# A change to a kernel

A Trainium2 kernel in Tile. Each change is traced through the code before it is run; then its result is given, and at the end why.

## The inputs

From the reference program:

~~~python
D_MODEL = 1024
BATCH = 1
SEQ = 1024
DEPTH = 2
CHUNK = 64
Q_BLOCK = 128
A_WIDTH = D_MODEL // 2
CONV_WIDTH = 31
B_WIDTH = D_MODEL // 2
LRU_BLOCKS = 8
LRU_BLOCK_DIM = B_WIDTH // LRU_BLOCKS
LRU_CONV_WIDTH = 4
LRU_C = 8.0
IN_WIDTH = 2 * A_WIDTH + 2 * B_WIDTH
DIFF_HEADS = D_MODEL // 128
DIFF_HEAD_DIM = 64
DIFF_V_DIM = 2 * DIFF_HEAD_DIM
QK_WIDTH = DIFF_HEADS * 2 * DIFF_HEAD_DIM
V_WIDTH = DIFF_HEADS * DIFF_V_DIM
ROPE_THETA = 10000.0
D_FF = ((8 * D_MODEL // 3 + 255) // 256) * 256
LN_EPS = 1e-5
DN_ALPHA = (2 * DEPTH) ** 0.25
DN_BETA = (8 * DEPTH) ** -0.25
N_EVEN = (DEPTH + 1) // 2
N_ODD = DEPTH // 2
NEG_INF = -1e30
DEPTH_2 = 1
N_MLSTM_HEADS = 4
MLSTM_WIDTH = D_MODEL // 2
V_HEAD_DIM = MLSTM_WIDTH // N_MLSTM_HEADS
QK_HEAD_DIM = V_HEAD_DIM // 2
QK_WIDTH_2 = N_MLSTM_HEADS * QK_HEAD_DIM
N_GATES = 4 * N_MLSTM_HEADS
CHUNK_2 = 128
N_FOURIER_GROUPS = 4
FOURIER_WIDTH = D_MODEL - MLSTM_WIDTH
FOURIER_GROUP_DIM = FOURIER_WIDTH // N_FOURIER_GROUPS
def setup_inputs(seed=0):
    out = dict(first_inputs(seed))
    for name, value in second_inputs(seed + 1).items():
        if name != "x":
            out[name + "_2"] = value
    return out
def setup_inputs(seed=0):
    import zlib
    import numpy as np
    out = dict(_drawn_inputs(seed))
    spreads = {}
    factors = {'even_cnorm_b': 3.012, 'even_b_a': 33.071, 'even_b_x': 8.0, 'odd_subln_g': 3.354}
    for name, (base, spread) in spreads.items():
        noise = np.random.default_rng([zlib.crc32(name.encode()), seed]).standard_normal(out[name].shape)
        drawn = base * np.exp(spread * noise) if base else spread * noise
        out[name] = __import__('jax').numpy.asarray(drawn.astype(out[name].dtype))
    for name, factor in factors.items():
        out[name] = (out[name] * factor).astype(out[name].dtype)
    return out
~~~

## The kernel

This version passes the check below. Parts that the changes do not touch are left out, as marked.

~~~python
import math
from contextlib import ExitStack
import numpy as np
import concourse.bass as bass
import concourse.tile as tile
from concourse import mybir
from concourse.masks import make_identity
F32 = mybir.dt.float32
F32R = mybir.dt.float32r
BF16 = mybir.dt.bfloat16
AF = mybir.ActivationFunctionType
ALU = mybir.AluOpType
AX = mybir.AxisListType
P = 128
S = 1024
D = 1024
KT = D // P
NTT = S // P
H512 = 512
EPS = 1e-5
DN_ALPHA = 4.0 ** 0.25
ALPHA2 = 2.0 ** 0.25
LAMBDA_INIT = 0.8 - 0.6 * math.exp(-0.3)
NF1 = 2816 // P
NF2 = 4096 // P
NEG = -1.0e30
LATE = 0
L2 = 2
DV = 1
LEAD = 2
FA, FB, FC = (4, 4, 3, 3, 3, 3, 2, 2), (4, 4, 4, 4, 1, 2, 2, 2), (2, 2, 2, 2, 1, 1, 1, 1)
ND2 = (2,) * 8
# ... lines 33 to 38 stand in the diff
LE, LO = 2, 2
LV, LF, TV, TF = 6, 4, 5, 3
COLS = {}
_n = 0
for _name, _w in (
    ("b_in", 16), ("conv_w", 124), ("conv_b", 4), ("cnorm_g", 4), ("cnorm_b", 4),
    ("lconv_w", 16), ("lconv_b", 4), ("b_a", 4), ("b_x", 4), ("lam", 4),
    ("subln_g", 1), ("b_ff1", 32), ("norm_w", 4), ("lqk", 4),
    ("c", 8), ("b_ada", 16), ("mix_g0", 8), ("mix_b0", 8), ("ffn_g0", 8), ("ffn_b0", 8), ("mix_g1", 8),
    ("mix_b1", 8),
):
    COLS[_name] = _n
    _n += _w
NCOL = _n
ROWS = ["mix_g0", "mix_b0", "ffn_g0", "ffn_b0", "mix_g1", "mix_b1", "ffn_g1", "ffn_b1",
        "ln1_g", "ln1_b", "ln2_g", "ln2_b", "b_ff2", "b_gate"] + [f"ada{m}" for m in range(6)]
def half(h):
    return slice(h * H512, (h + 1) * H512)
def blk(i):
    return slice(i * P, (i + 1) * P)
class Feat:
    def __init__(self, net):
        self.net, self.halves = net, [None, None]
    def __getitem__(self, h):
        if self.halves[h] is None:
            self.halves[h] = self.net.x16("xh"), self.net.x16("xl")
        return self.halves[h]
    def rows(self, k, i):
        hi, lo = self[i // 4]
        return hi[:, k, blk(i % 4)], lo[:, k, blk(i % 4)]
class Net:
    def __init__(self, ctx, tc, A):
        self.tc, self.nc, self.A = tc, tc.nc, A
        self.n = 0
        self.moments, self.sums = {}, {}
# ... lines 74 to 92 left out
    def name(self, s):
        self.n += 1
        return f"{s}_{self.n}"
    def c(self, name, i=0):
        k = COLS[name] + i
        return self.col[:, k:k + 1]
    def u(self, name, shape=(P, D), dt=F32):
        return self.up.tile(list(shape), dt, tag="u", name=self.name(name))
    def x16(self, name, shape=(P, KT, H512), dt=F32R):
        return self.xp.tile(list(shape), dt, tag="x", name=self.name(name))
    def small(self, name, w):
        return self.mp.tile([P, w], F32, tag=f"s{w}", name=self.name(name), bufs=16 if w <= 2 else (6 if w <= 8 else (2 if w > 16 else 1)))
    def tmp(self, name, bufs=3):
        return self.mp.tile([P, H512], F32, tag="t512", name=self.name(name), bufs=bufs)
    def pa(self, name):
        return self.psa.tile([P, H512], F32, tag="a", name=self.name(name))
    def pb(self, name):
        return self.psb.tile([P, D], F32, tag="b", name=self.name(name))
    def split(self, hi, lo, src):
        self.nc.scalar.copy(hi, src)
        self.nc.vector.tensor_sub(lo, src, hi.bitcast(F32))
    def raw(self, src, shape=(P, D)):
# ... lines 115 to 117 left out
    def wpair(self, r, shape=(P, D), pool=False):
# ... lines 119 to 123 left out
        self.split(hi, lo, r)
        return hi, lo
    def weight(self, src, shape=(P, KT, P), pool=False):
        return self.wpair(self.raw(src, shape), shape, pool)
    def mm3(self, out, l, r, first, last):
        mm = self.nc.tensor.matmul
        mm(out, l[0], r[0], start=first, stop=False)
        mm(out, l[0], r[1], start=False, stop=False)
        mm(out, l[1], r[0], start=False, stop=last)
    def feat_steps(self, out, w, x, h):
        for k in range(KT):
            self.mm3(out, (w[0][:, k, :], w[1][:, k, :]),
                     (x[h][0][:, k, :], x[h][1][:, k, :]), k == 0, k == KT - 1)
            if k % 2:
                yield
    def feat(self, out, w, x, h):
        for _ in self.feat_steps(out, w, x, h):
            pass
    def gb(self, g, b):
        t = []
        for n in (g, b):
            r = ROWS.index(n)
            t.append(self.u("gb"))
            self.nc.sync.dma_start(t[-1], self.A["rows"][r:r + 1, :].to_broadcast([P, D]))
        return t
    def rsqrt(self, out, var, scale, eps):
        nc = self.nc
        nc.gpsimd.tensor_scalar(out, var, scale, eps, op0=ALU.mult, op1=ALU.add)
        nc.gpsimd.tensor_tensor(out, out, self.mhalf[:, :out.shape[-1]], op=ALU.pow)
    def stats(self, t, n):
        nc = self.nc
        parts = (n + H512 - 1) // H512
        st = self.mp.tile([P, parts, 6], F32, tag=f"bn{parts}", name=self.name("st"), bufs=6)
        for j in range(parts):
            nc.vector.bn_stats(st[:, j, :], t[:, j * H512:min(n, (j + 1) * H512)])
        mv = self.small("mv", 2)
        nc.vector.bn_aggr(mv, st)
        rs = self.small("rs", 1)
        self.rsqrt(rs, mv[:, 1:2], 1.0, EPS)
        return mv, rs
    def sum_of(self, t):
        a = self.sums[id(t)] = self.small("sum", 1)
        return a
    def ln_stats(self, t):
        a = self.sums.pop(id(t), None)
        if a is None:
            mv, rs = self.stats(t, D)
            self.moments[id(t)] = mv[:, 0:1], rs, 1.0
            return
        nc = self.nc
        nm, sq, rs = self.small("nm", 1), self.small("sq", 1), self.small("rs", 1)
        (nc.vector if NMV else nc.gpsimd).tensor_scalar(nm, a, -1.0 / D, None, op0=ALU.mult)
        junk = self.mp.tile([P, D], BF16, tag="t512", name=self.name("junk"), bufs=3)
        nc.scalar.activation(junk, t, AF.Square, bias=nm, accum_out=sq)
        self.rsqrt(rs, sq, 1.0 / D, EPS)
        self.moments[id(t)] = nm, rs, -1.0
    def ln_apply(self, t, gb=None, eng=None, out=None, acc=False, on_dve=False):
        nc = self.nc
        o = t if out is None else out
        mu, rs, sign = self.moments.pop(id(t))
        if gb is not None and eng is None:
            nc.vector.scalar_tensor_tensor(o, t, mu, gb[0], op0=ALU.subtract if sign > 0 else ALU.add, op1=ALU.mult)
            nc.vector.scalar_tensor_tensor(o, o, rs, gb[1], op0=ALU.mult, op1=ALU.add,
                                           accum_out=self.sum_of(o) if acc else None)
        elif on_dve:
            nc.vector.tensor_scalar(o, t, mu, rs, op0=ALU.subtract if sign > 0 else ALU.add, op1=ALU.mult)
        else:
            nm = self.small("nm", 1)
            nc.gpsimd.tensor_scalar(nm, mu, -sign, rs, op0=ALU.mult, op1=ALU.mult)
            nc.scalar.activation(o, t, AF.Identity, bias=nm, scale=rs)
            if gb is not None:
                eng[0].tensor_mul(o, o, gb[0])
                eng[1].tensor_add(o, o, gb[1])
    def pipe(self, stages, tiles=range(NTT)):
        n = len(tiles)
        for t in range(n + max(lag for lag, _ in stages)):
            for lag, f in stages:
                if 0 <= t - lag < n:
                    f(tiles[t - lag])
    def to_feat(self, t, i, x, g=None, b=None, nd=4, small=False):
        nc = self.nc
        if small:
            ps = [self.pa("tr") for _ in range(2)]
            pk = [ps[k // 4][:, blk(k % 4)] for k in range(KT)]
        else:
            p = self.pb("tr")
            pk = [p[:, blk(k)] for k in range(KT)]
        for k in range(KT):
            nc.tensor.transpose(pk[k], t[:, blk(k)], self.ident)
        if g is not None:
            f = self.u("f", (P, KT, P))
            for k in range(KT):
                if k < nd:
                    nc.vector.tensor_scalar(f[:, k, :], pk[k], g[:, k:k + 1], b[:, k:k + 1],
                                            op0=ALU.mult, op1=ALU.add)
                else:
                    nc.scalar.activation(f[:, k, :], pk[k], AF.Identity, bias=b[:, k:k + 1],
                                         scale=g[:, k:k + 1])
# ... lines 222 to 224 left out
        self.split(hi[:, :, blk(i % 4)], lo[:, :, blk(i % 4)], f)
# ... lines 226 to 228 left out
    def load_w_out(self, src, k0):
        w = self.x16("woh", (P, 4, D)), self.x16("wol", (P, 4, D))
        for k in range(4):
            r = self.raw(src[:, k0 + k, :])
            self.split(w[0][:, k, :], w[1][:, k, :], r)
        return w
    def y_tile(self):
        y = self.u("y", (P, 2, 4, P), F32R)
        return y[:, 0], y[:, 1]
    def rows_half(self, p, y, w, h, first=True):
        for k in range(4):
            self.mm3(p, (y[0][:, k, :], y[1][:, k, :]),
                     (w[0][:, k, half(h)], w[1][:, k, half(h)]), first and k == 0, k == 3)
    def rows_out(self, y, w):
        p = self.pb("yo")
        for h in range(2):
            self.rows_half(p[:, half(h)], y, w, h)
        return p
    def softplus_small(self, out, y, w, z):
# ... lines 248 to 253 left out
        for d in (15, 13, 11, 9, 7, 5, 3):
            nc.vector.scalar_tensor_tensor(out, out, 1.0 / d, w, op0=ALU.add, op1=ALU.mult)
        nc.vector.scalar_tensor_tensor(out, out, 1.0, z, op0=ALU.add, op1=ALU.mult)
        nc.vector.tensor_scalar_mul(out, out, 2.0)
    def mixer_even(self, xr, xn, start):
        nc, A = self.nc, self.A
        x = Feat(self)
        w0 = []
        for h in range(2):
            w0.append(self.weight(A["w_in0"][4 - 4 * h]))
            for k in range(0, KT, 2):
                r = self.raw(A["xT"][h, :, k:k + 2, :], (P, 2, H512))
                self.split(x[h][0][:, k:k + 2, :], x[h][1][:, k:k + 2, :], r)
        ab = self.small("ab", 4)
        y = self.small("y", 4)
        sp = self.small("sp", 4)
# ... lines 270 to 273 left out
        ev = self.small("ev", 4)
        nc.gpsimd.memset(ev, math.e)
        nc.gpsimd.tensor_tensor(y, ev, ab, op=ALU.pow)
        w2 = self.small("w2", 4)
        self.softplus_small(sp, y, w2, self.small("z", 4))
        nc.vector.tensor_scalar(ab, lam, -1.0, 0.0, op0=ALU.mult, op1=ALU.max)
# ... lines 280 to 283 left out
        def proj(t, evac):
            w = self.weight(A["w_in0"][t])
            for h in range(2):
                p = self.pa("pi")
                self.feat(p, w, x, h)
                evac(p, h)
        ga = [self.u("ga") for _ in range(4)]
        co = [self.u("co") for _ in range(4)]
        wg = self.u("wg", (P, 8, P))
        nc.sync.dma_start(wg, A["w_gates"])
        recs = {}
        def a_proj(c):
            g = ga[c]
            def gate(p, h):
                nc.scalar.activation(g[:, half(h)], p, AF.Sigmoid, bias=self.c("b_in", 4 + c))
# ... lines 299 to 380 left out
        ys, st = {}, {}
        norm, feat = self.mixer_end(xr, xn, "mix_g0", "mix_b0")
        def prep0(i):
# ... lines 384 to 386 left out
            mv, rs = self.stats(p, H512)
            t = st[i] = self.tmp("t")
            nc.vector.tensor_scalar(t, p, mv[:, 0:1], rs, op0=ALU.subtract, op1=ALU.mult)
        def prep1(i):
# ... lines 391 to 394 left out
            for c in range(4):
                nc.scalar.activation(t[:, blk(c)], p[:, blk(c)], AF.Silu, scale=self.c("cnorm_g", c),
                                     bias=self.c("cnorm_b", c))
# ... lines 398 to 416 left out
        more = lambda i: start() if i == NTT - 1 else None
        self.pipe(pre + [(0, lambda i: feat(i - 4)), (LE, prod_a), (LE + ME[0], more), (LE + ME[1], more),
                         (LE + ME[2], more), (LE + 1, norm), (LE + 2, feat)], range(4, 8))
    def mixer_end(self, xr, xn, g, b):
# ... lines 421 to 423 left out
        def feat(i):
            self.to_feat(xr[i], i, xn, self.cols(g), self.cols(b), small=TSM)
# ... lines 426 to 434 left out
        for j, (hh, hl) in enumerate(hs):
# ... lines 436 to 444 left out
    def run_ffn(self, nf, front, down_weight, add, stages, tail, side=None, begin=None, ahead=(), late=LATE):
# ... lines 446 to 492 left out
    def ffn(self, x, xr, layer, stages, tail, side=None):
        nc, A = self.nc, self.A
        wgu, wdn = A[f"w_gu{layer}"], A[f"w_dn{layer}"]
        done = [False] * NTT
        def front(f):
            wg = self.weight(wgu[f, :, 0])
            wu = self.weight(wgu[f, :, 1])
            hh, hl = self.u("hh", dt=F32R), self.u("hl", dt=F32R)
# ... lines 501 to 517 left out
    def tail(self, xr, g, b, after):
# ... lines 519 to 523 left out
        def feat(i):
            if i == 0:
                st["gb"] = self.gb(g, b)
            self.to_feat(xr[i], i, x, self.cols(g), self.cols(b), small=TS0)
            self.nc.vector.tensor_mul(xr[i], xr[i], st["gb"][0])
            self.nc.vector.tensor_add(xr[i], xr[i], st["gb"][1])
        return [(TV, lambda i: after(i, x)), (TF, feat), (1, norm)], x
    def odd_start(self):
        nc, A = self.nc, self.A
        self.spill = self.dram.tile([S, D], F32, name="spill")
        c0 = COLS["lqk"]
        pr = self.small("pr", 2)
# ... lines 536 to 539 left out
        es = self.small("es", 2)
# ... lines 541 to 543 left out
        nc.gpsimd.tensor_tensor(ex, ev, es, op=ALU.pow)
# ... lines 545 to 568 left out
    def mixer_odd(self, x, xr, xn, start):
        nc, A = self.nc, self.A
# ... lines 571 to 576 left out
        def qk(hd):
            sq = [self.u("sq", dt=F32R) for _ in range(2)]
            hh = [self.u("kh", dt=F32R) for _ in range(2)]
            kl = self.u("kl", dt=F32R)
            qkt[hd] = sq, hh, kl
            ws = {}
# ... lines 583 to 585 left out
            for which, h in order:
# ... lines 587 to 589 left out
                scale = 1.0 if which else 0.125
# ... lines 591 to 618 left out
        def scores(hd, i):
            sq, hh, kl = qkt[hd]
            n = P * (i + 1)
            pm, l = [], self.small("l", 2)
# ... lines 623 to 643 left out
        def trans(hd, i):
            pm, r = stage[hd, i]
# ... lines 646 to 655 left out
        def pv(hd, i):
# ... lines 657 to 669 left out
            rs = self.small("rs", 1)
# ... lines 671 to 677 left out
        def heads4(i, h0):
# ... lines 679 to 685 left out
            p3 = pt.rearrange("p (k t) -> p k t", k=4)
# ... lines 687 to 709 left out
        for _ in qk(0):
# ... lines 711 to 743 left out
        for _ in last:
            pass
        norm, feat = self.mixer_end(xr, xn, "mix_g1", "mix_b1")
        more = lambda i: start() if i == NTT - 1 else None
        self.pipe([(0, lambda i: heads4(i, 4)), (LO + MO[0], more), (LO + 2, feat), (LO + 1, norm), (LO, o_prod),
                   (LO + MO[1], more), (LO + MO[2], more)])
    def ada(self):
        nc, A = self.nc, self.A
        self.mod = self.cst.tile([P, 16], F32, name="mod")
        self.modd = self.dram.tile([6, D], F32, name="modd")
# ... lines 754 to 756 left out
        for m in range(6):
            acc = self.u("acc")
            for k in range(KT):
                yield
                r = self.raw(A["w_ada"][m, :, k, :])
                if k == 0:
                    nc.vector.tensor_scalar_mul(acc, r, ca[:, 0:1])
                else:
                    nc.vector.scalar_tensor_tensor(acc, r, ca[:, k:k + 1], acc, op0=ALU.mult, op1=ALU.add)
            yield
            add = 1.0 if m in (1, 2, 4, 5) else 0.0
            if m < 2:
                p = self.pa("pm")
                for j in range(KT):
                    nc.tensor.matmul(p[:, j:j + 1], acc[:, blk(j)], self.ones[:, 0:1], start=True, stop=True)
# ... lines 772 to 774 left out
            else:
                p = self.pb("pm")
                for h in range(2):
                    nc.tensor.matmul(p[:, half(h)], self.ones, acc[:, half(h)], start=True, stop=True)
                r = self.rp.tile([P, D], F32, tag="raw", name=self.name("raw"))
                k = ROWS.index(f"ada{m}")
                nc.sync.dma_start(r[0:1, :], A["rows"][k:k + 1, :])
                nc.vector.scalar_tensor_tensor(r[0:1, :], p[0:1, :], add, r[0:1, :], op0=ALU.add, op1=ALU.add)
                nc.sync.dma_start(self.modd[m:m + 1, :], r[0:1, :])
    def mod_row(self, m):
        r = self.u("mrow")
        self.nc.sync.dma_start(r, self.modd[m:m + 1, :].to_broadcast([P, D]))
        return r
    def b2_tail(self, xr):
        nc, A = self.nc, self.A
        self.spill2 = self.dram.tile([S, D], F32, name="spill2")
        st, x = {}, Feat(self)
        def norm1(i):
            if i == 0:
                st["gb"] = self.gb("ffn_g1", "ffn_b1")
            self.ln_apply(xr[i], st["gb"], acc=True)
            nc.sync.dma_start(self.spill2[blk(i), :], xr[i])
        def norm2(i):
            self.ln_apply(xr[i], on_dve=N2)
        def feat(i):
            if i == 0:
                st["w"] = self.v2_weights(0)
                self.v1 = []
            self.to_feat(xr[i], i, x, self.mod[:, 8:16], self.mod[:, 0:8], ND2[i], TS)
        def vals(i):
            self.v2_tile(x, st["w"], i, 0)
        stats = lambda i: self.ln_stats(xr[i])
        return [(1, stats), (L2, stats), (LV, vals), (LF, feat), (1, norm1), (L2, norm2)], x
    def v2_weights(self, q):
        return [self.weight(self.A["w_v2"][q, :, 4 * j:4 * j + 4, :], (P, 4, 2 * P)) for j in range(2)]
    def v2_tile(self, x, w, i, q):
        p = self.pa("pv")
        for k in range(KT):
            self.mm3(p[:, :256], x.rows(k, i),
                     (w[k // 4][0][:, k % 4, :], w[k // 4][1][:, k % 4, :]), k == 0, k == KT - 1)
        h = 0
        while h < 2:
            n = 4 * i + 2 * q + h
            run = min(2 - h, 7 - n % 7)
            if n // 7 == len(self.v1):
                t = self.u("v1", (P, 7, P + 1))
                self.nc.gpsimd.memset(t[:, :, P:P + 1], 1.0)
                self.v1.append(t)
# ... lines 823 to 825 left out
    def block2_mix(self, x):
        nc, A = self.nc, self.A
        spill, v1 = self.spill2, self.v1
        ogd = self.dram.tile([4, P, S], F32, name="ogd")
        zd = self.dram.tile([4, P, S], F32, name="zd")
        yfd = self.dram.tile([4, P, S], F32, name="yfd")
# ... lines 832 to 835 left out
        w = self.weight(A["w_g2"], (P, KT, 40))
        for h in range(2):
            p = self.pa("pg")
            for k in range(KT):
                self.mm3(p[0:40, :], (w[0][:, k, :], w[1][:, k, :]),
                         (x[h][0][:, k, :], x[h][1][:, k, :]), k == 0, k == KT - 1)
            nc.scalar.copy(gr[0:40, half(h)], p[0:40, :])
# ... lines 843 to 847 left out
        def s64():
            k = next(n64)
            return gt_[:, k // 2, 64 * (k % 2):64 * (k % 2) + 64]
        g0 = self.small("g0", 16)
        r13 = ROWS.index("b_gate")
        nc.sync.dma_start(g0, A["rows"][r13:r13 + 1, 0:16].to_broadcast([P, 16]))
        pt = self.pa("pt")
        for i in range(NTT):
            nc.tensor.transpose(pt[:, 40 * i:40 * i + 40], gr[0:40, blk(i)], self.ident[0:40, 0:40])
        p3 = pt[:, 0:320].rearrange("p (t g) -> p t g", g=40)
        gi, gf, ex, y, lw, sp, gz = (s64() for _ in range(7))
        nc.vector.tensor_tensor(f3(gi), p3[:, :, 0:8], g0[:, 0:8].unsqueeze(1).to_broadcast([P, 8, 8]), op=ALU.add)
        nc.vector.tensor_tensor(f3(gf), p3[:, :, 32:40], g0[:, 8:16].unsqueeze(1).to_broadcast([P, 8, 8]), op=ALU.add)
# ... lines 861 to 872 left out
        for src, dst in ((gf, RF), (gi, RI)):
            zf, zb = s64(), s64()
            nc.gpsimd.memset(zf, 0.0)
            nc.gpsimd.memset(zb, 0.0)
            nc.gpsimd.tensor_copy(f3(zf)[:, :, 0:4], f3(src)[:, :, 0:4])
            nc.gpsimd.tensor_copy(f3(zb)[:, :, 4:8], f3(src)[:, :, 4:8])
            p = self.pb("pz")
            for c in range(8):
                nc.tensor.matmul(p[0:8, blk(c)], f3(zf)[:, c, :], self.ident, start=True, stop=False)
                nc.tensor.matmul(p[0:8, blk(c)], f3(zb)[:, 7 - c, :], jrev, start=False, stop=True)
            nc.scalar.copy(dst[0:8, :], p[0:8, :])
# ... lines 884 to 889 left out
        pm, pw = self.u("pm", dt=F32R), self.u("pw", dt=F32R)
        for t in (pm, pw):
            nc.gpsimd.memset(t[0:40, :].bitcast(F32), 0.0)
        dec = self.small("dec", 8)
        nc.gpsimd.memset(ST, 0.0)
        nc.vector.tensor_tensor_scan(B[0:8, :], mk[0:8, :], RF[0:8, :], 0.0, op0=ALU.mult, op1=ALU.add)
# ... lines 896 to 899 left out
        mp = self.small("mprev", 8)
        nc.vector.memset(mp[0:8, 0:1], 0.0)
        nc.vector.tensor_add(mp[0:8, 1:8].unsqueeze(2), ch(M)[:, 0:7, P - 1:P], ch(B)[:, 0:7, P - 1:P])
        nc.vector.tensor_sub(ch(RF), mp[0:8, :].unsqueeze(2).to_broadcast([8, 8, P]), ch(M))
        nc.scalar.activation(RF[0:8, :], RF[0:8, :], AF.Exp)
        for t, src, sign in ((pw, RF, 1.0), (pm, M, -1.0)):
            nc.scalar.mul(t[0:8, :], src[0:8, :], sign)
            nc.vector.scalar_tensor_tensor(t[32:40, :], src[0:8, :], sign, t[0:8, :].bitcast(F32),
                                           op0=ALU.mult, op1=ALU.subtract)
            nc.vector.tensor_copy(t[64:104, :], t[0:40, ::-1])
        nc.vector.tensor_add(B[0:8, :], B[0:8, :], M[0:8, :])
        nc.scalar.activation(ST[32:40, :], B[0:8, :], AF.Exp, scale=-1.0)
        nc.vector.tensor_sub(ch(RI), ch(ST), ch(M)[:, :, P - 1:P].to_broadcast([8, 8, P]))
        nc.scalar.activation(ST[64:72, :], RI[0:8, :], AF.Exp)
        nc.vector.tensor_sub(mp[0:8, :].unsqueeze(2), mp[0:8, :].unsqueeze(2), ch(M)[:, :, P - 1:P])
# ... lines 915 to 917 left out
        TM = [self.u("TM", (P, 8, P)) for _ in range(2)]
        sm, sw = self.u("sm", (P, 8, P), F32R), self.u("sw", (P, 4, P), F32R)
        cm = self.u("cm")
        def proj_steps(t, evac):
            w = self.weight(A["w_in2"][t])
            for h in range(2):
                p = self.pa("pi")
                self.feat(p, w, x, h)
                evac(p, h)
                yield
        def proj(t, evac):
            for _ in proj_steps(t, evac):
                pass
        kq = [self.u("kq") for _ in range(4)]
        kT, qT = kq[:2], kq[2:]
        def kq_proj(t):
            proj(t, lambda p, h: nc.scalar.mul(kq[t][:, half(h)], p, 0.125 if t >= 2 else 1.0))
# ... lines 935 to 937 left out
        for t in (sm, sw):
            nc.gpsimd.memset(t[0:40].bitcast(F32), 0.0)
        for o in (0, 32):
            i8 = self.ident[o:o + 8, o:o + 8].unsqueeze(2)
            nc.vector.tensor_copy(sm[o:o + 8], i8.to_broadcast([8, 8, P]))
# ... lines 943 to 945 left out
        for t in (sm, sw):
            nc.vector.tensor_copy(t[64:104], t[0:40])
        mask = cm[:, 0:256].rearrange("p (d t) -> p d t", d=2)
        nc.sync.dma_start(mask, A["mask"])
        nc.sync.dma_start(cm[:, 256:512].rearrange("p (a b) -> p a b", a=2), A["dft_c"])
        CC, SS = cm[:, 256:384], cm[:, 384:512]
        z3 = cm[:, 512:1024].rearrange("p (g t) -> p g t", g=4)
        nc.gpsimd.memset(z3, 0.0)
        kq_proj(2)
        for src, t in ((ST, TM[0]), (STr, TM[1])):
            p = self.pb("ptm")
            for j in range(8):
                nc.tensor.transpose(p[:, blk(j)], src[:, blk(j)], self.ident)
            nc.scalar.copy(t, p.rearrange("p (j g) -> p j g", g=P))
        tm = lambda d, j, q, r: TM[d][:, j, 32 * q + r:32 * q + r + 1]
        kq_proj(3)
        pd = self.pa("pd")
        dcol = self.small("dcol", 32)
# ... lines 964 to 967 left out
        for pr in range(2):
            p = self.pb("pk")
            for j in range(8):
                nc.tensor.transpose(p[:, blk(j)], kT[pr][:, blk(j)], self.ident)
            t = self.u("ktok", (P, 8, P))
            nc.scalar.copy(t, p.rearrange("p (j g) -> p j g", g=P))
            ktok.append(t)
        for g in range(4):
            d, pr = g // 2, g % 2
            rows = slice(64 * d, 64 * d + 40)
            p = self.pb("pw")
            for h in range(2):
                nc.tensor.matmul(p[:, half(h)], sw[rows, g, :], pw[rows, half(h)], start=True, stop=True)
            t = self.u("qs")
            nc.vector.tensor_mul(t, p, qT[pr])
            qs.append(t)
        C = [self.u("C", (P, 7, P + 1)) for _ in range(4)]
        def states():
            for c in range(7):
                for g in range(4):
                    d, pr = g // 2, g % 2
                    cs = C[g]
                    j = 7 - c if d else c
                    p = self.pb("pc")[:, 0:H512]
                    kw = self.small("kw", P)
                    for e in range(2):
                        r = 2 * g + e
                        nc.vector.tensor_scalar(kw[:, 64 * e:64 * e + 64], ktok[pr][:, j, 64 * e:64 * e + 64],
                                                tm(d, j, 2, r), None, op0=ALU.mult)
                        nc.tensor.matmul(p[64 * e:64 * e + 64, 0:P + 1], kw[:, 64 * e:64 * e + 64],
                                         vv(j, 2 * pr + e), start=True, stop=True)
                    if c == 0:
                        nc.scalar.copy(cs[:, 0, :], p[:, 0:P + 1])
                    else:
                        nc.vector.scalar_tensor_tensor(cs[:, c, :], cs[:, c - 1, :],
                                                       dcol[:, 8 * g + c:8 * g + c + 1],
                                                       p[:, 0:P + 1], op0=ALU.mult, op1=ALU.add)
                    yield
        zs = self.small("zs", 8)
        def feats():
            for g in range(4):
                def evz(p, h):
                    z = self.tmp("z")
# ... lines 1011 to 1069 stand in the diff
                        if d == 0:
                            nc.vector.tensor_scalar_mul(o, p3[:, e, 0:P], dn[:, e:e + 1])
                        else:
# ... lines 1073 to 1078 stand in the diff
                    p = self.pa("pu")
                    for g in range(4):
                        last = not (a == 1 and q == 0)
                        nc.tensor.matmul(p[:, blk(g)], zz[g][:, a, blk(q)], m, start=True, stop=last)
                        if not last:
# ... lines 1084 to 1090 stand in the diff
                    for a in range(2):
                        self.mm3(acc[g], (u4(q, 0)[:, a, blk(g)], u4(q, 1)[:, a, blk(g)]),
                                 (dt[0][:, a, :], dt[1][:, a, :]), q == 0 and a == 0, q == 3 and a == 1)
# ... lines 1094 to 1100 stand in the diff
                p, y = acc[g], self.tmp("y")
                nc.vector.tensor_copy(y[:, 0:1], p0[:, g:g + 1])
                nc.scalar.copy(y[:, 1:512], p[:, 0:511])
                nc.sync.dma_start(yfd[g, :, 0:512], y)
                y = self.tmp("y")
                nc.scalar.copy(y[:, 0:1], p[:, 511:512])
                nc.vector.tensor_copy(y[0:64, 1:], p[64:128, 510::-1])
                nc.vector.tensor_copy(y[64:128, 1:], p[0:64, 510::-1])
                nc.scalar.copy(y[0:1, 1:], p[0:1, 510::-1])
# ... lines 1110 to 1155 stand in the diff
            for h in range(4):
                st = self.mp.tile([P, 6], F32, tag="bn4", name=self.name("st"), bufs=4)
                nc.vector.bn_stats(st, hh[h])
# ... lines 1159 to 1187 stand in the diff
                                           accum_out=self.sum_of(xr[i]) if S2 else None)
        def norm1(i):
            self.ln_apply(xr[i], gb, acc=S3)
        def norm2(i):
            t = self.u("h2")
# ... lines 1193 to 1199 stand in the diff
        x = Feat(self)
        for i in range(NTT):
            self.to_feat(h2[i], i, x)
        g2 = self.mod_row(5)
        r12 = ROWS.index("b_ff2")
        b2 = self.u("b2")
        nc.sync.dma_start(b2, A["rows"][r12:r12 + 1, :].to_broadcast([P, D]))
        nc.gpsimd.tensor_mul(b2, b2, g2)
        cnt = [0] * NTT
        st = {}
        def front(f):
            w1 = self.weight(A["w_f1"][f])
            hh, hl = self.u("hh", dt=F32R), self.u("hl", dt=F32R)
            for h in range(2):
                p = self.pa("pf")
                self.feat(p, w1, x, h)
                t = self.tmp("t")
                nc.scalar.activation(t, p, AF.Relu, bias=self.c("b_ff1", f))
                nc.vector.tensor_mul(t, t, t)
                self.split(hh[:, half(h)], hl[:, half(h)], t)
                yield hh, hl
        def down_weight(f):
            r = self.raw(A["w_f2"][f])
            nc.gpsimd.tensor_mul(r, r, g2)
            return self.wpair(r, pool=True)
        def add(i, p, last):
            nc.vector.scalar_tensor_tensor(xr[i], xr[i], 1.0 if cnt[i] else ALPHA2, p, op0=ALU.mult, op1=ALU.add,
                                           accum_out=self.sum_of(xr[i]) if last and S4 else None)
            if cnt[i] == 2:
                nc.gpsimd.tensor_add(xr[i], xr[i], b2)
            cnt[i] += 1
        def norm(i):
# ... lines 1232 to 1234 left out
            nc.sync.dma_start(out[blk(i), :], xr[i])
        run = self.run_ffn(NF2, front, down_weight, add, [(1, lambda i: self.ln_stats(xr[i])), (1, norm)], 3)
        next(run)
        next(run)
def layout(inp):
# ... lines 1240 to 1244 left out
    out["xT"] = f(x.T.reshape(KT, P, 2, H512).transpose(2, 1, 0, 3))
# ... lines 1246 to 1252 left out
    wg = np.zeros((P, 8, P), np.float32)
    for j, n in enumerate(("even_w_a", "even_w_x")):
        for c in range(4):
            wg[0:64, 4 * j + c, 0:64] = g[n][0, 2 * c]
            wg[64:128, 4 * j + c, 64:128] = g[n][0, 2 * c + 1]
    out["w_gates"] = wg
    for l in range(2):
        a, b = tiles(g["ffn_w_gate"][l], P), tiles(g["ffn_w_up"][l], P)
        out[f"w_gu{l}"] = f(np.stack([a, b], axis=2))
        out[f"w_dn{l}"] = f(g["ffn_w_down"][l].reshape(NF1, P, D))
    wq = g["odd_w_qkv"][0]
    q, k = tiles(wq[:, :D], P), tiles(wq[:, D:2 * D], P)
    out["w_qk"] = f(np.stack([q, k], axis=1).reshape(16, P, KT, P))
    out["w_v"] = tiles(wq[:, 2 * D:], 2 * P)
# ... lines 1267 to 1287 left out
    put("norm_w", g["mlstm_norm_w_2"][0])
    put("c", g["c_2"][0])
    put("b_ada", g["b_ada_2"][0][:2 * D])
    for j, n in enumerate(("q1", "q2", "k1", "k2")):
# ... lines 1292 to 1298 left out
    rows = np.zeros((len(ROWS), D), np.float32)
    for l in range(2):
        rows[4 * l] = g["mix_ln_g"][l]
        rows[4 * l + 1] = g["mix_ln_b"][l]
        rows[4 * l + 2] = g["ffn_ln_g"][l]
        rows[4 * l + 3] = g["ffn_ln_b"][l]
    for j, n in enumerate(("ln1_g", "ln1_b", "ln2_g", "ln2_b", "b_ff2")):
        rows[8 + j] = g[n + "_2"][0]
    rows[14:20] = g["b_ada_2"][0].reshape(6, D)
    rows[13, :16] = g["b_gate_2"][0].reshape(4, 4)[[0, 2, 1, 3]].reshape(16)
    out["rows"] = rows
    out["w_ada"] = f(g["w_ada_2"][0].reshape(KT, P, 6, D).transpose(2, 1, 0, 3))
    w = g["w_in_2"][0]
    out["w_in2"] = tiles(np.concatenate([w[:, 256:512], w[:, 0:256], w[:, 1536:2048], w[:, 1024:1536]], axis=1), P)
    out["w_v2"] = tiles(w[:, 512:1024], 2 * P)
    wg = np.zeros((D, 40), np.float32)
    for j, (src, dst) in enumerate(((0, 0), (8, 4), (4, 32), (12, 36))):
        wg[:, dst:dst + 4] = w[:, 2048 + src:2048 + src + 4]
    out["w_g2"] = kmaj(wg)
    fr = np.concatenate([np.arange(64), [64], np.arange(127, 64, -1)])
    perm = np.concatenate([np.arange(512)] + [512 + P * q_ + fr for q_ in range(4)])
    out["w_out2"] = kmaj(f(g["w_out_2"][0][perm]))
    out["w_f1"] = tiles(g["w_ff1_2"][0], P)
    out["w_f2"] = f(g["w_ff2_2"][0].reshape(NF2, P, D))
# ... lines 1323 to 1325 left out
    sc = 1.0 / math.sqrt(S * P)
    th = 2.0 * math.pi / P
    cc = sc * np.concatenate([np.cos(th * ch * cd), np.cos(th * ch * ce)], axis=1)
    sd = np.sin(th * ch * cd) * (cd > 0)
    ss = sc * np.concatenate([-sd, sd], axis=1)
    out["dft_c"] = f(np.stack([cc, ss], axis=1))
    t = np.arange(512, dtype=np.int64)[:, None]
    s_ = np.arange(1, 513, dtype=np.int64)[None, :]
    ang = 2.0 * math.pi * ((t * s_) % S) / S
    ct, st = np.cos(ang), np.sin(ang)
    st[:, 511] = 0.0
    st[0] = (-1.0) ** s_[0]
# ... lines 1338 to 1342 left out
    out["mask"] = msk
    return out
def build(tc, A, out):
    with ExitStack() as ctx:
        net = Net(ctx, tc, A)
        xr, x = [], Feat(net)
        stages, xo = net.tail(xr, "ffn_g0", "ffn_b0", net.odd_after(xr))
        run = net.ffn(x, xr, 0, stages, 3)
        net.mixer_even(xr, x, next(run))
        next(run)
        xr, x = [], Feat(net)
        stages, x2 = net.b2_tail(xr)
        run = net.ffn(x, xr, 1, stages, T2, net.ada())
        net.mixer_odd(xo, xr, x, next(run))
        next(run)
        xr, h2 = net.block2_mix(x2)
        net.block2_ff(xr, h2, out)
def kernel(**inputs):
    import concourse.bacc as bacc
    from concourse.bass_utils import run_bass_kernel_spmd
    nc = bacc.Bacc("TRN2", target_bir_lowering=False, num_devices=1)
    arrays = layout(inputs)
    A = {}
    for n, a in arrays.items():
        A[n] = nc.dram_tensor(n, a.shape, mybir.dt.from_np(a.dtype), kind="ExternalInput").ap()
    out = nc.dram_tensor("y", (S, D), F32, kind="ExternalOutput").ap()
# ... lines 1369 to 1371 left out
    return r.results[0]["y"].reshape(1, S, D)
~~~

## The check

Each version is built for the chip and then run in the instruction-level simulator with its race detector on. The run must end, and the outputs must be finite and agree with the reference within bounds. A version can fail by a data race, a semaphore race, a deadlock, NaN or inf, wrong values, a read of memory that it has not written, or a refusal by the build. The simulator fills memory that was never written with NaN and refuses most reads of bytes that still belong to an earlier tile. Tile gives a tile its slot at its first write; tiles of one tag take their slots in the order in which the code first writes them, while other ready work may be reordered; a deadlock over slots is found when the kernel is built.

## Change 1, to the kernel above

~~~diff
--- before.py
+++ after.py
@@ -33,6 +33,10 @@
 TS, TS0, TSM, T2 = True, False, True, 3
 SE, SO, S2, S3, S4 = 1, 0, 1, 0, 1
 NC1 = 0
+EY = 2
+FF = (2, 2, 2, 2, 2, 2, 1, 1, 2, 1, 1, 2, 1, 1, 2, 1)
+FW = (0, 0, 0, 0, 0, 0, 1, 1, 1, 1, 1, 1, 1, 1, 0, 0)
+FE = (1, 1, 1, 1, 1, 1, 1, 1, 1, 1, 1, 1, 1, 1, 1, 1)
 AF0, AS = 8, (0, 0, 0)
 ME, MO = (0, 1, 2), (1, 0, 2)
 NMV, N2 = 0, 1
@@ -1011,59 +1015,58 @@
                     nc.scalar.activation(z, p, AF.Identity, accum_out=zs[:, 2 * g + h:2 * g + h + 1])
                     nc.sync.dma_start(zd[g, :, half(h)], z)
                 yield from proj_steps(4 + g, evz)
-            for g in range(4):
-                def evo(p, h):
-                    t = self.tmp("og")
-                    nc.scalar.activation(t, p, AF.Sigmoid)
-                    nc.sync.dma_start(ogd[g, :, half(h)], t)
-                yield from proj_steps(8 + g, evo)
-        sg = states()
-        for _ in feats():
-            for _ in range(2):
-                next(sg, None)
-        for _ in sg:
-            pass
-        sc, zq = (self.x16(n, (P, 4, D), F32) for n in ("sc", "zq"))
-        uv = [self.x16("uv", (P, 4, D)) for _ in range(2)]
-        u4 = lambda q, l: uv[l][:, q, :].rearrange("p (a c) -> p a c", a=2)
-        zz = [zq[:, g, :].rearrange("p (a t) -> p a t", a=2) for g in range(4)]
+            for gs in ((0,), (1,), (2, 3)):
+                ws_ = [self.weight(A["w_in2"][8 + g]) for g in gs]
+                for h in range(2):
+                    for g, w in zip(gs, ws_):
+                        p, t = self.pa("pi"), self.tmp("og")
+                        self.feat(p, w, x, h)
+                        nc.scalar.activation(t, p, AF.Sigmoid)
+                        nc.scalar.mul(t, t, self.c("norm_w", g))
+                        nc.sync.dma_start(ogd[g, :, half(h)], t)
+                        yield (g, h) == (3, 0)
         H = {}
         def weights(pr, e, dst):
+            es = slice(64 * e, 64 * e + 64)
             for d in range(2):
                 r = 4 * d + 2 * pr + e
                 rows = slice(64 * d, 64 * d + 40)
-                p = self.pb("pmb")
+                t = dst[d]
                 for h in range(2):
-                    nc.tensor.matmul(p[:, half(h)], sm[rows, r, :], pm[rows, half(h)], start=True, stop=True)
-                t = dst[d]
-                for j in range(8):
-                    nc.vector.scalar_tensor_tensor(t[:, blk(j)], p[:, blk(j)], tm(d, j, 0, r), mask[:, d, :],
-                                                   op0=ALU.add, op1=ALU.add)
+                    p = self.pa("pmb")
+                    nc.tensor.matmul(p, sm[rows, r, :], pm[rows, half(h)], start=True, stop=True)
+                    for j in range(4):
+                        nc.vector.scalar_tensor_tensor(t[:, blk(4 * h + j)], p[:, blk(j)], tm(d, 4 * h + j, 0, r),
+                                                       mask[:, d, :], op0=ALU.add, op1=ALU.add)
                 nc.scalar.activation(t, t, AF.Exp)
-            es = slice(64 * e, 64 * e + 64)
-            p = self.pb("ps")
-            for j in range(8):
-                nc.tensor.matmul(p[:, blk(j)], kT[pr][es, blk(j)], qT[pr][es, blk(j)], start=True, stop=True)
-            for d in range(2):
-                nc.vector.tensor_mul(dst[d], dst[d], p)
+                yield
+            for h in range(2):
+                p = self.pa("ps")
+                for j in range(4):
+                    b = blk(4 * h + j)
+                    nc.tensor.matmul(p[:, blk(j)], kT[pr][es, b], qT[pr][es, b], start=True, stop=True)
+                for d in range(2):
+                    nc.vector.tensor_mul(dst[d][:, half(h)], dst[d][:, half(h)], p)
+                yield
         def heads(pr, ws):
             hp = H[pr] = [self.u("H", (P, 4, 2 * P)) for _ in range(2)]
             for j in range(8):
                 for d in range(2):
                     g = 2 * d + pr
                     c = 7 - j if d else j
-                    p = self.pb("pn")
+                    p = self.pa("pn")
+                    p3 = p.rearrange("p (e v) -> p e v", v=256)
                     for e in range(2):
-                        o = p[:, e * H512:e * H512 + P + 1]
+                        o = p3[:, e, 0:P + 1]
                         es = slice(64 * e, 64 * e + 64)
                         nc.tensor.matmul(o, ws[e][d][:, blk(j)], vv(j, 2 * pr + e), start=True, stop=(c == 0))
                         if c > 0:
                             nc.tensor.matmul(o, qs[g][es, blk(j)], C[g][es, c - 1, :], start=False, stop=True)
-                    p3 = p.rearrange("p (e v) -> p e v", v=H512)
                     dn = self.small("dn", 2)
-                    nc.scalar.activation(dn.unsqueeze(2), p3[:, :, P:P + 1], AF.Abs)
                     r0 = 2 * g
-                    nc.vector.tensor_max(dn, dn, TM[d][:, j, 32 + r0:32 + r0 + 2])
+                    nc.vector.scalar_tensor_tensor(dn, p3[:, :, P], -1.0, TM[d][:, j, 32 + r0:32 + r0 + 2],
+                                                   op0=ALU.mult, op1=ALU.max)
+                    nc.vector.tensor_max(dn, dn, p3[:, :, P])
                     nc.vector.reciprocal(dn, dn)
                     for e in range(2):
                         o = hp[j // 4][:, j % 4, e * P:(e + 1) * P]
@@ -1073,6 +1076,17 @@
                             nc.vector.scalar_tensor_tensor(o, p3[:, e, 0:P], dn[:, e:e + 1], o,
                                                            op0=ALU.mult, op1=ALU.add)
                     yield
+        def fold():
+            for g in range(4):
+                za, zb = self.tmp("za"), self.tmp("zb")
+                nc.sync.dma_start(za, zd[g, :, 0:512])
+                nc.sync.dma_start(zb, zd[g, :, 512:1024])
+                t = zz[g]
+                nc.vector.tensor_add(t[:, 0, 1:], za[:, 1:512], zb[:, 511:0:-1])
+                nc.vector.tensor_sub(t[:, 1, 1:], za[:, 1:512], zb[:, 511:0:-1])
+                nc.gpsimd.tensor_copy(t[:, 0, 0:1], za[:, 0:1])
+                nc.gpsimd.memset(t[:, 1, 0:1], 0.0)
+                nc.gpsimd.tensor_copy(z3[:, g, 0:1], zb[:, 0:1])
         def fourier():
             for q in range(4):
                 for a, m in ((0, CC), (1, SS)):
@@ -1084,7 +1098,8 @@
                             nc.tensor.matmul(p[:, blk(g)], z3[:, g, :], CC, start=False, stop=True)
                     self.split(u4(q, 0)[:, a, :], u4(q, 1)[:, a, :], p)
                     yield
-            acc = [self.pa("pf") for _ in range(4)]
+            acc2 = [self.pb("pf") for _ in range(2)]
+            acc = [acc2[g // 2][:, half(g % 2)] for g in range(4)]
             for q in range(4):
                 dt = self.weight(A["dft_t"][q], (P, 2, H512))
                 for g in range(4):
@@ -1094,7 +1109,7 @@
                     yield
             zt = self.small("zt", 4)
             nc.vector.tensor_reduce(zt.unsqueeze(2), zs.rearrange("p (g h) -> p g h", h=2), axis=AX.X, op=ALU.add)
-            p0 = self.pb("p0")
+            p0 = self.pa("p0")
             for g in range(4):
                 nc.tensor.matmul(p0[:, g:g + 1], CC, zt[:, g:g + 1], start=True, stop=True)
             for g in range(4):
@@ -1110,46 +1125,76 @@
                 nc.scalar.copy(y[64:65, 1:], p[64:65, 510::-1])
                 nc.sync.dma_start(yfd[g, :, 512:1024], y)
                 yield
-        ws = [[sc[:, 2 * e + d, :] for d in range(2)] for e in range(2)]
-        weights(0, 0, ws[0])
-        for g in range(4):
-            za, zb = self.tmp("za"), self.tmp("zb")
-            nc.sync.dma_start(za, zd[g, :, 0:512])
-            nc.sync.dma_start(zb, zd[g, :, 512:1024])
-            t = zz[g]
-            nc.vector.tensor_add(t[:, 0, 1:], za[:, 1:512], zb[:, 511:0:-1])
-            nc.vector.tensor_sub(t[:, 1, 1:], za[:, 1:512], zb[:, 511:0:-1])
-            nc.gpsimd.tensor_copy(t[:, 0, 0:1], za[:, 0:1])
-            nc.gpsimd.memset(t[:, 1, 0:1], 0.0)
-            nc.gpsimd.tensor_copy(z3[:, g, 0:1], zb[:, 0:1])
-        weights(0, 1, ws[1])
+        sg, ws = states(), None
+        for free in feats():
+            for _ in range(2):
+                next(sg, None)
+            if free:
+                for _ in sg:
+                    pass
+                sc = self.x16("sc", (P, 4, D), F32)
+                ws = [[sc[:, 2 * e + d, :] for d in range(2)] for e in range(2)]
+                wg = (s_ for e in range(2) for s_ in weights(0, e, ws[e]))
+            elif ws:
+                for _ in range(4):
+                    next(wg, None)
+        for _ in wg:
+            pass
+        zq = self.x16("zq", (P, 4, D), F32)
+        uv = [self.x16("uv", (P, 4, D)) for _ in range(2)]
+        u4 = lambda q, l: uv[l][:, q, :].rearrange("p (a c) -> p a c", a=2)
+        zz = [zq[:, g, :].rearrange("p (a t) -> p a t", a=2) for g in range(4)]
+        fold()
         fg = fourier()
+        ws1 = [[zq[:, 2 * e + d, :] for d in range(2)] for e in range(2)]
+        wg = (s_ for e in range(2) for s_ in weights(1, e, ws1[e]))
         for n, _ in enumerate(heads(0, ws)):
-            next(fg, None)
-            if n % 2:
+            for _ in range(FF[n]):
                 next(fg, None)
-        ws1 = [[self.u("W") for d in range(2)] for e in range(2)]
-        weights(1, 0, ws1[0])
-        for _ in range(2):
-            next(fg, None)
-        weights(1, 1, ws1[1])
-        for _ in fg:
+            for _ in range(FW[n]):
+                next(wg, None)
+        for _ in wg:
             pass
-        hg = heads(1, ws1)
-        next(hg)
-        w = [self.load_w_out(A["w_out2"], k) for k in (4, 0)]
-        for _ in hg:
+        ys, w = {}, []
+        def gather(i):
+            oy = self.u("oy", (P, 2, 4, P))
+            nc.sync.dma_start(oy[:, 0], ogd[:, :, blk(i)].rearrange("h p t -> p h t"))
+            nc.sync.dma_start(oy[:, 1], yfd[:, :, blk(i)].rearrange("h p t -> p h t"))
+            yf = self.y_tile()
+            self.split(*yf, oy[:, 1])
+            ys[i] = [yf, oy, None]
+        def prod_f(i):
+            p, y = self.pb("yo"), ys[i][0]
+            ys[i][2] = p
+            for h in range(2):
+                for k in range(4):
+                    self.mm3(p[:, half(h)], (y[0][:, k, :], y[1][:, k, :]),
+                             (w[0][0][:, k, half(h)], w[0][1][:, k, half(h)]), k == 0, False)
+                    if k % 2:
+                        yield
+        def early():
+            for _ in fg:
+                yield
+            w.append(self.load_w_out(A["w_out2"], 4))
+            for i in range(EY):
+                gather(i)
+            yield
+            for i in range(EY):
+                yield from prod_f(i)
+        eg = early()
+        for n, _ in enumerate(heads(1, ws1)):
+            for _ in range(FE[n]):
+                next(eg, None)
+        for _ in eg:
             pass
+        w.append(self.load_w_out(A["w_out2"], 0))
         g1 = self.mod_row(2)
         gb = self.gb("ln1_g", "ln1_b")
         rows = (self.mod_row(4), self.mod_row(3))
-        xr, h2, ys, oys = [], [], {}, {}
-        def gather(i):
-            yf, ym = self.y_tile(), self.y_tile()
-            oy = self.u("oy", (P, 2, 4, P))
-            nc.sync.dma_start(oy[:, 0], ogd[:, :, blk(i)].rearrange("h p t -> p h t"))
-            nc.sync.dma_start(oy[:, 1], yfd[:, :, blk(i)].rearrange("h p t -> p h t"))
-            self.split(*yf, oy[:, 1])
+        xr, h2 = [], []
+        def moments(i):
+            if i >= EY:
+                gather(i)
             mv = self.small("mv4", 8)
             m3 = mv.rearrange("p (h t) -> p h t", t=2)
             hh = [H[h // 2][i // 4][:, i % 4, (h % 2) * P:(h % 2 + 1) * P] for h in range(4)]
@@ -1159,29 +1204,30 @@
                 nc.vector.bn_aggr(m3[:, h, :], st)
             rs = self.small("rs4", 4)
             self.rsqrt(rs, m3[:, :, 1], 1.0, EPS)
-            ys[i] = yf, ym, oy, m3, rs, hh
+            nm = self.small("nm4", 4)
+            nc.vector.scalar_tensor_tensor(nm, m3[:, :, 0], -1.0, rs, op0=ALU.mult, op1=ALU.mult)
+            ys[i].append((nm, rs, hh))
             xr.append(self.u("xr"))
             nc.sync.dma_start(xr[i], spill[blk(i), :])
         def prep(i):
-            yf, ym, oy, m3, rs, hh = ys[i]
+            oy, (nm, rs, hh) = ys[i][1], ys[i].pop()
             for h in range(4):
-                nc.vector.tensor_scalar(hh[h], hh[h], m3[:, h, 0:1], rs[:, h:h + 1],
-                                        op0=ALU.subtract, op1=ALU.mult)
+                nc.scalar.activation(hh[h], hh[h], AF.Identity, bias=nm[:, h:h + 1], scale=rs[:, h:h + 1])
             p = self.pa("pt")
             for h in range(4):
                 nc.tensor.transpose(p[:, blk(h)], hh[h], self.ident)
-            t = self.tmp("t")
-            for h in range(4):
-                nc.vector.scalar_tensor_tensor(t[:, blk(h)], p[:, blk(h)], self.c("norm_w", h), oy[:, 0, h, :],
-                                               op0=ALU.mult, op1=ALU.mult)
-            self.split(*ym, t.rearrange("p (h t) -> p h t", h=4))
+            t, ym = self.tmp("t"), self.y_tile()
+            t3 = t.rearrange("p (h t) -> p h t", h=4)
+            nc.vector.tensor_mul(t3, p.rearrange("p (h t) -> p h t", h=4), oy[:, 0])
+            self.split(*ym, t3)
+            ys[i].append(ym)
         def prod(i):
-            p, y = self.pb("yo"), ys.pop(i)[:2]
-            for n in range(2):
-                for h in range(2):
-                    for k in range(4):
-                        self.mm3(p[:, half(h)], (y[n][0][:, k, :], y[n][1][:, k, :]),
-                                 (w[n][0][:, k, half(h)], w[n][1][:, k, half(h)]), n + k == 0, n + k == 4)
+            if ys[i][2] is None:
+                for _ in prod_f(i):
+                    pass
+            p, y = ys[i][2], ys.pop(i)[3]
+            for h in range(2):
+                self.rows_half(p[:, half(h)], y, w[1], h, False)
             t = self.u("gm")
             nc.vector.tensor_mul(t, p, g1)
             nc.vector.scalar_tensor_tensor(xr[i], xr[i], ALPHA2, t, op0=ALU.mult, op1=ALU.add,
@@ -1193,7 +1239,7 @@
             self.ln_apply(xr[i], rows, (nc.gpsimd, nc.gpsimd), t)
             h2.append(t)
         stats = lambda i: self.ln_stats(xr[i])
-        self.pipe([(3, stats), (4, stats), (1, prep), (3, norm1), (4, norm2), (2, prod), (0, gather)])
+        self.pipe([(3, stats), (4, stats), (1, prep), (3, norm1), (4, norm2), (2, prod), (0, moments)])
         return xr, h2
     def block2_ff(self, xr, h2, out):
         nc, A = self.nc, self.A
~~~

### Trace

1. Hunks in order.
- Constants: `EY`, `FF`, `FW`, `FE`, trip counts only.
- `feats`: gate projections grouped, `norm_w` multiplied into `og`, yields a flag; tags "a", "t512"; `ogd`.
- Old driver and the `sc`, `zq`, `uv` allocations (tag "x") move down.
- `weights` becomes a generator; PSUM tag "b" to "a".
- `heads`: `pn` to tag "a", view `v=256`; `Abs` replaced by two VectorE ops.
- `fold`: moved code.
- `fourier`: `acc` to halves of two "b" tiles, `p0` to "a".
- Driver: `sc` filled during `feats`; `ws1` aliases `zq`; `early`, `gather`, `prod_f`; second `load_w_out` later.
- `moments`, `prep`, `prod`, `pipe`: `nm4`, ScalarE normalisation, two-part product.

2. `feats`. Each yield gives `(g, h) == (3, 0)`; `proj_steps` yields None. The order for `(2, 3)` is (2,0), (3,0), (2,1), (3,1). After (3,0), `x[0]` has had its last projection read, so its two "x" slots can be released for `sc`. `states` has 28 yields; 8 + 6 feats yields times 2 gives 28 by then, and the `for _ in sg` drains the rest. Two more feats yields pull 4 + 4 of the 8 yields of `wg`. The counts agree. `nc.scalar.mul(t, t, self.c("norm_w", g))` takes a per-partition pointer, which ScalarE accepts as scale. Partitions of `t` are channels of head `g`, matching the old `self.c("norm_w", h)` on the transposed tile.

3. `weights`. `p = self.pa("pmb")` is 512 wide, one bank. `blk(4 * h + j)` of `t` pairs with `blk(j)` of `p` and `tm(d, 4 * h + j, 0, r)`; h=1, j=3 gives block 7. The four score matmuls are each `start=True, stop=True`, so clearing bits harms nothing. All share the rows `es`, one row tile per `p`. The step closes.

4. `heads`, values. `p3[:, e, 0:P + 1]` covers columns 0..128 and 256..384, both inside 512. Do the two groups break each other's written bits? The order is e=0 start, e=0 accumulate, e=1 start, e=1 accumulate. The e=1 start clears bits only after e=0 is complete, and data stays. For `dn`: max(-den, TM), then max with den, equals max(|den|, TM). Each op has one PSUM tensor input. The values hold.

5. `heads`, banks. In the old code `o = p[:, e * H512:...]` put e=0 and e=1 in different banks of a "b" tile. Now both lie in one bank. The accumulating matmul uses `qs[g][es, blk(j)]` and `C[g][es, c - 1, :]`, with K=64: partitions 0..63 for e=0, partitions 64..127 for e=1. These are two different row tiles. Both write all 128 output partitions, so they share every quadrant of that bank. The first case is j=0, d=1, where c=7; then every j from 1 for d=0, and j=1 to 6 for d=1. The TensorE sequence into the bank is: full K=128 (e=0), rows 0..63, full K=128 (e=1), rows 64..127.

The Trainium skill, page "PSUM — Partial Sum Buffer", states that different row tiles may not access one bank at the same time, that software must synchronise them, and that two writes from different row tiles of one tiling mode into one bank and quadrant raise a collision. Does anything order rows 0..63 against rows 64..127? Both are on TensorE, and Tile gives two TensorE instructions queue order only. They write disjoint columns. Between them stands the full-array matmul of e=1, which uses all row groups. The Trainium skill, page "TensorE: Matmul & The Clock Gate", states that matmuls start and end in program order and that overlap arises between distinct row groups. The e=1 tile matmul follows the full matmul, which shares rows with the e=0 tile matmul. That is a physical argument for separation, but no semaphore stands between the two row-tile writes. The old layout avoided the question altogether by using separate banks. The suspicion stays open as a bank conflict.

6. `ws1` aliasing `zq`. `weights(1, 0, ...)` writes `zq[:, 0, :]` first. `fourier` reads `zz[g]` in its first 8 yields. `FF` sums 2,4,6,8 by n=3, and the first `wg` step comes at n=6. All reads of `zz` are traced before the overwrite, so the dependency is tracked. `FW` sums to 8, the yields of `wg`. `fold` writes all of `zz` before the reads: columns 1.. by add and sub, column 0 by copy and memset.

7. `fourier` counts. `FF` sums to 12+1+1+2+1+1+2+1+1+2+1 = 25. With the printed yields, 8 come first, then 16 accumulation steps if the yield stands per g, then 4 outputs: 28. Step 25 creates `p0` and evacuates g=0. `early` takes the remaining 3, one yield after gathering, then 2 tiles × 4 = 8: 12 of 16 pulls. Each `acc[g]` is one full bank, so the open groups are independent. `gather` reads `yfd` after `fg` is exhausted.

8. Slots of tag "b". The pool sizes stand in lines left out. The old code held four "a" tiles, four banks, which leaves four banks, two "b" slots. `acc2` holds both; `weights` and `heads` now use "a", and `p0` too, so nothing else asks for "b" meanwhile. `prod_f(0)` and `prod_f(1)` take both after the `acc` reads. They are held until `prod(0)` and `prod(1)`. `prep` uses "a"; `prod(2)` asks for "b" after `prod(0)` has read its tile. No cycle appears.

9. Slots of tag "x". `sc`, `zq`, two `uv`: as before. `load_w_out(..., 4)` needs two slots; `uv` is finished and `sc` ended with `heads(0)`. `load_w_out(..., 0)` comes after `heads(1)`. `zq` lives longer, but four "u" tiles `W` go. Early `oy` and `yf` add four "u" tiles in their place. The slot counts are left out.

10. `ys` bookkeeping. `gather` gives `[yf, oy, None]`; `moments` appends; `prep` pops it and appends `ym` at index 3. In `p, y = ys[i][2], ys.pop(i)[3]` the left read comes first. `prod_f` starts each half at k=0 and never stops; `rows_half(..., False)` continues and stops at k=3. The halves are separate banks and no other start touches them. `w[0]` (k0=4) goes with `yf`, `w[1]` with `ym`, as before. `nm = -mean * rs` with scale `rs` equals the old normalisation. `nm4` shares tag "s4", six slots, with `rs4` and `zt`: two pairs live at most.

11. Weighing. Indices, counts, aliasing and accumulation flags close. One new hazard remains: step 5, two row tiles writing one PSUM bank with no wait, met on nearly every trip of `heads`. The intervening full-array matmul shares rows with both and, by the stated program order of matmuls, separates them; the riskiest access is `nc.tensor.matmul(o, qs[g][es, blk(j)], ...)` for e=1, and the line that closes it is the preceding `nc.tensor.matmul(o, ws[e][d][:, blk(j)], vv(j, 2 * pr + e), start=True, ...)`. That closure rests on queue order, not a wait. The forecast is a pass by a modest margin, with a bank conflict the likeliest failure, then a slot deadlock.

Verdict before the run: it passes the check (chance of passing: 57 in 100).

### Result

The version failed with a data race.

~~~text
PsumBankConflict: PSUM bank conflict (core 0): PE WRITE(pn_3186_19488) and the earlier PE WRITE(pn_3186_19488) both use PSUM bank 3, partitions 0-31, and nothing orders them: the earlier instruction is PE instruction #11972 and engine PE is only synchronized with PE instructions through #11965. PSUM collision: two Tensor Engine matmuls from different row tiles (stationary operands at SBUF partitions 0 and 64, tiling mode 64x128) write the same PSUM bank quadrant (partitions 0-127 and 0-127) without ordering. The PE array runs different row tiles of one tiling mode concurrently; on trn2 this is NRT error 1004 (PSUM_COLLISION) at 4 or more fp32 columns per matmul and silently wrong sums at 1-2 columns.
Prior Instruction I-19490 :  PE Matmult out=[dt.float32@pn_3186_19488_set:[[512, 128], [1, 129]]] in=[dt.float32@C_3041_18636_set+774:[[903, 64], [1, 129]], dt.float32@qs_3036_18627_set:[[1024, 64], [1, 128]]] start_tensor_calc=False stop_tensor_calc=True tile_size=(64, 128) tile_position=(0, 0) 
Current Instruction I-19492 :  PE Matmult out=[dt.float32@pn_3186_19488_set+256:[[512, 128], [1, 129]]] in=[dt.float32@C_3041_18636_set+58566:[[903, 64], [1, 129]], dt.float32@qs_3036_18627_set+65536:[[1024, 64], [1, 128]]] start_tensor_calc=False stop_tensor_calc=True tile_size=(64, 128) tile_position=(64, 0)  update:S[PE_49]+=6
~~~

## Trying a fix

Step 5 found this: #11972 and the current instruction are e=0 and e=1 of `qs[g][es, blk(j)]`, tiles (0, 0) and (64, 0), in bank 3. `C` offset 774 is 6 × 129: c=7, step 5's first case. Each e needs its own bank again.

~~~diff
--- before.py
+++ after.py
@@ -1055,8 +1055,7 @@
                     g = 2 * d + pr
                     c = 7 - j if d else j
-                    p = self.pa("pn")
-                    p3 = p.rearrange("p (e v) -> p e v", v=256)
+                    p3 = [self.pa("pn") for _ in range(2)]
                     for e in range(2):
-                        o = p3[:, e, 0:P + 1]
+                        o = p3[e][:, 0:P + 1]
                         es = slice(64 * e, 64 * e + 64)
                         nc.tensor.matmul(o, ws[e][d][:, blk(j)], vv(j, 2 * pr + e), start=True, stop=(c == 0))
@@ -1065,14 +1064,16 @@
                     dn = self.small("dn", 2)
                     r0 = 2 * g
-                    nc.vector.scalar_tensor_tensor(dn, p3[:, :, P], -1.0, TM[d][:, j, 32 + r0:32 + r0 + 2],
-                                                   op0=ALU.mult, op1=ALU.max)
-                    nc.vector.tensor_max(dn, dn, p3[:, :, P])
+                    for e in range(2):
+                        de, pe = dn[:, e:e + 1], p3[e][:, P:P + 1]
+                        nc.vector.scalar_tensor_tensor(de, pe, -1.0, TM[d][:, j, 32 + r0 + e:32 + r0 + e + 1],
+                                                       op0=ALU.mult, op1=ALU.max)
+                        nc.vector.tensor_max(de, de, pe)
                     nc.vector.reciprocal(dn, dn)
                     for e in range(2):
                         o = hp[j // 4][:, j % 4, e * P:(e + 1) * P]
                         if d == 0:
-                            nc.vector.tensor_scalar_mul(o, p3[:, e, 0:P], dn[:, e:e + 1])
+                            nc.vector.tensor_scalar_mul(o, p3[e][:, 0:P], dn[:, e:e + 1])
                         else:
-                            nc.vector.scalar_tensor_tensor(o, p3[:, e, 0:P], dn[:, e:e + 1], o,
+                            nc.vector.scalar_tensor_tensor(o, p3[e][:, 0:P], dn[:, e:e + 1], o,
                                                            op0=ALU.mult, op1=ALU.add)
                     yield
~~~

Two live "a" tiles take two banks, so the row tiles no longer meet; a later trip's reuse waits for VectorE's reads. The old `acc` held four "a" tiles at once, so two `pn` tiles beside `p0` fit, and "b" stays free for `acc2`. The denominators are the same, column by column. The main risk is a later fault that this stop hid, in `early`, `prod_f` or the reuse of `zq`; a pass is likelier. Chance of passing: 80 in 100.

The patched version passed the check.

The pass confirms that one "a" tile per `e` in `heads` cures the race: the row tiles now write separate banks, and the "a" slots suffice (the patched version was not run on a chip). The feared later fault did not appear. The patch writes no explicit wait and keeps the rest of the change; it gives up packing both values of `e` into one `pn` tile and the two-column forms of `scalar_tensor_tensor` and `tensor_max` on `dn`.

## Why change 1 failed

The deciding rule is in the Trainium skill, page "PSUM — Partial Sum Buffer": writes to one bank from different row tiles of one tiling mode need synchronisation by software, disjoint columns or not, and at four or more fp32 columns per matmul a chip reports their overlap in one quadrant as an error. Before the change `o = p[:, e * H512:e * H512 + P + 1]` protected these lines by giving each `e` its own bank.

The trace in hindsight. Step 5 found the exact pair, the first trip and the rule, and left the suspicion open. Step 11 then closed it: "The intervening full-array matmul shares rows with both and, by the stated program order of matmuls, separates them". That took in-order start and end to mean no overlap. The TensorE page cited in step 5 describes tiled matmuls that start about 4 ns apart and run together while still in program order, so program order alone is no separation. The full-array matmul lay between the two instructions of the message, which still reports that nothing orders them; the run does not show whether a chip would overlap them across it.

Step 5 had already recorded that no semaphore stands between the two writes and that their columns are disjoint. With the demand for software synchronisation, that pointed to a failure by a data race.

The slot deadlock ranked second was not a fault: the patched version keeps those allocations, takes two `pn` tiles per trip, and passed.

To carry over. When two matmul outputs lie in the same quadrant of one PSUM bank, compare the start partitions of their stationary operands; if they are different row tiles of one tiling mode, queue order is no synchronisation, and the race detector does not credit a matmul issued between them: give each row tile its own PSUM bank, unless a wait or an explicit drain orders the writes.
